# A change to a kernel

A Trainium2 kernel in Tile. Each change is traced through the code before it is run; then its result is given, and at the end why.

## The inputs

From the reference program:

~~~python
D_MODEL = 2048
BATCH = 1
SEQ = 256
DEPTH = 1
DEC_BATCH = 8
DEC_SEQ = 4
PAST_LEN = 2048
PAGE_SIZE = 128
N_MEM = 256
EPS = 1e-6
D_INNER = D_MODEL
SSD_HEAD_DIM = 64
SSD_HEADS = D_INNER // SSD_HEAD_DIM
D_STATE = 128
N_GROUPS = 4
HEADS_PER_GROUP = SSD_HEADS // N_GROUPS
SSD_CONV = 4
CONV_DIM = D_INNER + 2 * N_GROUPS * D_STATE
SSD_CHUNK = 128
GLA_HEADS = 4
GLA_KEY_DIM = D_MODEL // 2
GLA_VAL_DIM = D_MODEL
GLA_HEAD_K = GLA_KEY_DIM // GLA_HEADS
GLA_HEAD_V = GLA_VAL_DIM // GLA_HEADS
GATE_RANK = 16
GATE_TAU = 16.0
GLA_CHUNK = 64
CROSS_HEADS = 4
CROSS_HEAD_DIM = D_MODEL // CROSS_HEADS
FFN_DIM = 5632
FFN_CONV = 3
IN_SIZES = (D_INNER, CONV_DIM, SSD_HEADS, GLA_KEY_DIM, GLA_KEY_DIM, GLA_VAL_DIM, GLA_VAL_DIM, GATE_RANK, D_MODEL, D_MODEL)
IN_DIM = D_INNER + CONV_DIM + SSD_HEADS + 2 * GLA_KEY_DIM + 2 * GLA_VAL_DIM + GATE_RANK + 2 * D_MODEL
kernel_name = "hybrid_ssd_gla_memx_convffn_step"
~~~

The reference program's inputs, by name, type and shape:

~~~text
x_prompt: float32 [1, 256, 2048]
x_sample: float32 [8, 4, 2048]
cache_mem_k: float32 [8, 256, 4, 512]
cache_mem_v: float32 [8, 256, 4, 512]
state_ssd_conv: float32 [8, 3, 3072]
state_ssd: float32 [8, 32, 64, 128]
state_gla: float32 [8, 4, 256, 512]
state_ffn_conv: float32 [8, 2, 11264]
mem_prompt: float32 [1, 256, 2048]
norm_mix: float32 [2048]
w_in: float32 [2048, 15408]
ssd_conv_w: float32 [4, 3072]
ssd_conv_b: float32 [3072]
ssd_dt_bias: float32 [32]
ssd_A_log: float32 [32]
ssd_D: float32 [32]
ssd_norm: float32 [2048]
w_ssd_out: float32 [2048, 2048]
w_gla_gate: float32 [16, 1024]
b_gla_gate: float32 [1024]
gla_norm: float32 [512]
w_gla_out: float32 [2048, 2048]
w_mix_out: float32 [2048, 2048]
norm_cross: float32 [2048]
norm_mem: float32 [2048]
w_cq: float32 [2048, 2048]
w_ck: float32 [2048, 2048]
w_cv: float32 [2048, 2048]
w_co: float32 [2048, 2048]
norm_ffn: float32 [2048]
w_up: float32 [2048, 11264]
ffn_conv_w: float32 [3, 11264]
ffn_conv_b: float32 [11264]
w_down: float32 [5632, 2048]
norm_final: float32 [2048]
~~~

## The kernel

This version passes the check below. Parts that the changes do not touch are left out, as marked.

~~~python
# ... lines 1 to 4 stand in the diff
from concourse._compat import with_exitstack
from concourse.masks import make_identity
F32 = mybir.dt.float32
F32R = mybir.dt.float32r
I32 = mybir.dt.int32
ACT = mybir.ActivationFunctionType
ALU = mybir.AluOpType
AX = mybir.AxisListType
PSUM = bass.MemoryType.PSUM
P = 128
D = 2048
KT = D // P
SEQ = 256
NB = 8
NL = 4
NS = NB * NL
T = SEQ + NS
# ... lines 22 to 34 left out
def hybrid_step(ctx: ExitStack, tc: tile.TileContext, I: dict, O: list):
    nc = tc.nc
    (y_p, y_s, o_pconv, o_pssd, o_pgla, o_pffn, o_pmk, o_pmv, o_sconv, o_sssd, o_sgla, o_sffn) = O
    V, S, G = nc.vector, nc.scalar, nc.gpsimd
    MM, TR = nc.tensor.matmul, nc.tensor.transpose
    def pool(name, bufs=1, **kw):
# ... lines 41 to 46 left out
    def acc_tile():
        return ps.tile([P, 512], F32, tag="acc", bufs=4, name="acc")
    def mm_tile():
        return ps.tile([P, 512], F32, tag="mm", bufs=3, name="mm")
    def la_tile():
        return ps.tile([P, 512], F32, tag="la", bufs=1, name="la")
    ident = const.tile([P, P], F32, name="ident")
    make_identity(nc, ident)
    ones = const.tile([P, P], F32, name="ones")
    V.memset(ones, 1.0)
# ... lines 57 to 60 left out
    V.tensor_tensor(fold4, ident[:, 0:NS], ident[:, NS:2 * NS], ALU.add)
    for q in (2, 3):
        V.tensor_tensor(fold4, fold4, ident[:, q * NS:(q + 1) * NS], ALU.add)
# ... lines 64 to 74 left out
    last_lo = [None]
# ... lines 76 to 79 left out
        last_lo[0] = V.tensor_tensor(lo, raw, hi, ALU.subtract)
# ... lines 81 to 83 left out
    def later(n, fn):
        due.append((loads_done[0] + n, fn))
        due.sort(key=lambda x: x[0])
# ... lines 87 to 103 left out
    def proj_w(load, ncol, X, nk, cons, N=T):
        nt = (ncol + P - 1) // P
        accs = [acc_tile() for _ in range(nt)]
        for k0 in range(0, nk, 4):
            kn = min(4, nk - k0)
            raw = load(k0, kn)
            for s0 in range(0, kn, 2):
                hi, lo = wsplit(raw[:, s0:s0 + 2, :])
                for j in range(nt):
                    m = min(P, ncol - j * P)
                    a = accs[j][0:m, 0:N]
                    cs = slice(j * P, j * P + m)
                    for k in range(2):
                        xh, xl = X(k0 + s0 + k)
                        MM(a, hi[:, k, cs], xh, start=(k0 + s0 + k == 0), stop=False)
                        MM(a, hi[:, k, cs], xl, start=False, stop=False)
                    for k in range(2):
                        xh, xl = X(k0 + s0 + k)
                        MM(a, lo[:, k, cs], xh, start=False, stop=(k0 + s0 + k == nk - 1))
# ... lines 123 to 127 left out
    def proj(w, c0, ncol, X, nk, cons, row0=0):
        def load(k0, kn):
            return wload(w[row0 + k0 * P:row0 + (k0 + kn) * P, c0:c0 + ncol].rearrange("(k p) n -> p k n", p=P))
        return proj_w(load, ncol, X, nk, cons)
    def run(*gens):
        for g in gens:
            for _ in g:
                pass
    def chain(*gens):
        for g in gens:
            yield from g
    def weave(main, bg, n_main, n_bg):
        done = 0
        for i, _ in enumerate(main):
            while done < (i + 1) * n_bg // n_main:
                if next(bg, STOP) is STOP:
                    break
                done += 1
        run(bg)
    def split_from(hi, lo, src, scale):
        S.activation(hi, src, ACT.Identity, scale=scale)
        V.scalar_tensor_tensor(lo, src, scale, hi, ALU.mult, ALU.subtract)
    def split(hi, lo, src):
        S.copy(hi, src)
        V.tensor_tensor(lo, src, hi, ALU.subtract)
    def diag(blk, src):
        f = blk.rearrange("p b t -> p (b t)")
        V.tensor_copy(bass.AP(f.tensor, f.offset, [list(f.ap[0]), [NS + NL, NB], [1, NL]]),
                      src.rearrange("p (b l) -> p b l", l=NL))
# ... lines 157 to 160 left out
    def halves(alloc, name):
        ts = [alloc(f"{name}{i}") for i in range(2)]
        def at(k, n=None):
            t, o = ts[k // 8], k % 8
            if n is None:
                return t[:, o, :], t[:, 8 + o, :]
            return t[:, o:o + n, :], t[:, 8 + o:8 + o + n, :]
# ... lines 168 to 176 stand in the diff
        return a
    def rstd_from(pl, ssq, n, four=False):
        r = pl.tile([P, T], F32, tag="rstd", bufs=1, name="rstd")
        S.activation(r, ssq, ACT.Ln, scale=1.0 / n, bias=epsc[:, 1:2] if four else epsc[:, 0:1])
        S.activation(r, r, ACT.Exp, scale=-0.5)
        return r
# ... lines 183 to 185 left out
    G.affine_select(causal, ones, pattern=[[1, P]], compare_op=ALU.is_ge, fill=0.0, base=0, channel_multiplier=-1)
# ... lines 187 to 189 left out
    bsel = p1.tile([NS, NB, NL], F32, name="bsel")
    G.affine_select(bsel, ones[0:NS, 0:NS], pattern=[[-4, NB], [0, NL]], compare_op=ALU.is_ge, fill=0.0, base=0,
                    channel_multiplier=1)
    G.affine_select(bsel, bsel, pattern=[[4, NB], [0, NL]], compare_op=ALU.is_ge, fill=0.0, base=3, channel_multiplier=-1)
    bmask = p1.tile([P, NB], F32, name="bmask")
# ... lines 195 to 207 left out
    elcol = p1.tile([P, KT, NB], F32, name="elcol")
    scst = p1.tile([P, 24, 24], F32, name="scst")
    rg = p1.tile([P, 4], F32, name="rg")
    cdm = p1.tile([P, NB, NS], F32, name="cdm")
# ... lines 212 to 214 left out
    qdm = p1.tile([P, 2, NB, NS], F32, name="qdm")
    for z in (cdm, att, ats, atsl.bitcast(F32), qdm, lr3.bitcast(F32), gw3.bitcast(F32), dtbd):
        G.memset(z, 0.0)
# ... lines 218 to 225 left out
    X = halves(bigr, "xn")
    with pool("p0") as p0:
# ... lines 228 to 230 left out
        V.tensor_copy(bsel_rep, bsel.rearrange("p b l -> p (b l)").unsqueeze(1).to_broadcast([NS, 4, NS]))
        bsel_rep = bsel_rep.rearrange("p r t -> p (r t)")
        smask = p0.tile([NS, NS], F32, name="smask")
        G.affine_select(smask, causal[0:NS, 0:NS], pattern=[[-4, NB], [0, NL]], compare_op=ALU.is_ge, fill=0.0, base=0,
                        channel_multiplier=1)
        irep = p0.tile([NS, 4, NS], F32, name="irep")
        V.tensor_copy(irep, ident[0:NS, 0:NS].unsqueeze(1).to_broadcast([NS, 4, NS]))
        gm_f = p0.tile([P, P], F32, name="gm_f")
        G.affine_select(gm_f, causal, pattern=[[-64, 2], [0, 64]], compare_op=ALU.is_ge, fill=0.0, base=0,
                        channel_multiplier=1)
        V.tensor_copy(gmask, gm_f)
        vrow = p0.tile([P, P], F32, name="vrow")
        mrow = p0.tile([KT, P], F32, name="mrow")
        mt = p0.tile([P, 2, D], F32, tag="rows", name="mt")
# ... lines 245 to 250 stand in the diff
        def mem_prep(k):
# ... lines 252 to 257 stand in the diff
            n = r.shape[1]
            v = p0.tile([P, 3], F32, tag="rv", bufs=2, name="rv")[:, 0:n]
            q = p0.tile([P, 3], F32, tag="rq", bufs=2, name="rq")[:, 0:n]
            V.tensor_scalar(v, r, 1.0 / D, EPS, ALU.mult, ALU.add)
            last_root[0] = S.activation(r, v, ACT.Sqrt)
            V.reciprocal(r, r)
# ... lines 264 to 267 left out
        mrs = p0.tile([P, 2], F32, name="mrs")
        def mem_proj(w, hd, dst, prep=None):
            def feed():
                for k0 in range(0, KT, 2):
                    src = w[k0 * P:(k0 + 2) * P, 512 * hd:512 * hd + 512].rearrange("(k p) n -> p k n", p=P)
                    if prep is not None and k0 == 0:
# ... lines 274 to 280 stand in the diff
                        mem_load(nc.sync, 256 * k0, 256 * k0 + 512)
                        if k0 == 4:
                            mem_load(nc.sync, 1536, 2048)
                    for k in range(2):
                        if prep is not None:
                            prep(k0 + k)
# ... lines 287 to 297 stand in the diff
                    MM(accs[m], mn_hi[:, kk, ms_], hi[:, 0, :], start=(kk == 0), stop=False)
                    MM(accs[m], mn_lo[:, kk, ms_], hi[:, 0, :], start=False, stop=False)
                for m in range(2):
                    ms_ = slice(m * P, (m + 1) * P)
                    MM(accs[m], mn_hi[:, kk, ms_], lo[:, 0, :], start=False, stop=(kk == KT - 1))
                yield
            if prep is not None:
                V.tensor_reduce(mrs, mss, AX.X, ALU.add)
                root(mrs)
            t = p0.tile([P, 2, 512], F32, tag="mp", bufs=2, name="mp")
            for m in range(2):
# ... lines 309 to 318 stand in the diff
                i, q = kk // 2 % 2, kk // 4
                S.activation(sq, mt[:, i, q * 512:(q + 1) * 512], ACT.Square, accum_out=mss[:, i, q:q + 1])
        with tc.manual_schedule(engines={mybir.EngineType.PE, mybir.EngineType.Activation, mybir.EngineType.DVE,
                                        mybir.EngineType.SP}):
            wm = mm_tile()
            for _ in range(8):
                MM(wm[:, 0:P], ones, ones, start=True, stop=True)
            run(mem_proj(I["w_ck"], 0, o_pmk, prep_mem))
        xp = p0.tile([P, 2, D], F32, tag="rows", name="xp")
        xs = p0.tile([P, D], F32, name="xs")
        G.memset(xs, 0.0)
        xts = [xp[:, 0, :], xp[:, 1, :], xs]
        G.dma_start(out=dtb, in_=I["ssd_dt_bias"].unsqueeze(1))
        G.dma_start(out=alog, in_=I["ssd_A_log"].unsqueeze(1))
        r = 0
        for nm, n in names:
            G.dma_start(out=vrow[r:r + n, :], in_=I[nm].rearrange("(t p) -> t p", p=P))
            vofs[nm] = (r, n)
            r += n
        crow = p0.tile([96, P], F32, name="crow")
        G.dma_start(out=crow, in_=I["ssd_conv_w"].rearrange("k (t p) -> (k t) p", p=P))
        drow = p0.tile([P, 2 * KT], F32, name="drow")
        G.dma_start(out=drow, in_=I["ssd_D"].unsqueeze(0).to_broadcast([P, 2 * KT]))
        srow = p0.tile([96, 6, P], F32, name="srow")
        for q in range(6):
# ... lines 344 to 359 stand in the diff
            a = mm_tile()
            TR(a[:, 0:r], vrow[0:r, :], ident[0:r, 0:r])
            TR(a[:, 128:224], crow, ident[0:96, 0:96])
            yield
            V.tensor_copy(vcol[:, 0:r], a[:, 0:r])
            V.tensor_scalar(scw, a[:, 128:224], 0.5, None, ALU.mult)
# ... lines 366 to 373 left out
            for i in range(3):
                V.tensor_scalar(dg[:, i, :], ident, ss[:, i:i + 1], None, ALU.mult)
            yield
            a = mm_tile()
            MM(a[:, 0:T], ones, dg.rearrange("p c t -> p (c t)")[:, 0:T], start=True, stop=True)
            V.tensor_copy(rtok, a[:, 0:T])
        rtok = p0.tile([P, T], F32, name="rtok")
        def x_prep():
            gx = vec("norm_mix")
            for k in range(KT):
                a = mm_tile()
                for i, xt in enumerate(xts):
                    TR(a[:, i * P:(i + 1) * P], xt[:, k * P:(k + 1) * P], ident)
                if k % 2 == 0:
                    xf = p0.tile([P, 2, T], F32, tag="xf", bufs=3, name="xf")
                S.copy(xf[:, k % 2, :], a[:, 0:T])
# ... lines 390 to 393 left out
                split_from(*X(k), xr, gx[:, k:k + 1])
                yield
            for q in range(2):
                a = mm_tile()
                for i in range(3):
                    TR(a[:, i * 96:(i + 1) * 96], srow[:, 3 * q + i, :], ident[0:96, 0:96])
# ... lines 400 to 402 left out
            MM(a[:, 0:NB], bsel_rep, ident[0:NS, 0:NS].rearrange("p (b l) -> p b l", l=NL)[:, :, 0], start=True, stop=True)
            V.tensor_copy(bmask, a[:, 0:NB])
# ... lines 405 to 408 left out
        weave(mem_proj(I["w_cv"], 0, o_pmv), x_norm(), KT, 18)
        weave(chain(mem_proj(I["w_ck"], 1, o_pmk), mem_proj(I["w_cv"], 1, o_pmv)), x_prep(), 2 * KT - 2, 19)
# ... lines 411 to 496 left out
    pa = pa_cm.__enter__()
    def a4(name):
        return pa.tile([P, 4, T], F32, tag="a4", bufs=4, name=name)
    def b2(name):
        return pa.tile([P, 512], F32, tag="b2", bufs=10, name=name)
    def r2(name):
        return pa.tile([P, 512], F32R, tag="r2", bufs=3, name=name)
    def c4(shape, name):
        return pa.tile(shape, F32, tag="c4", bufs=6, name=name)
    def e2(name):
        return pa.tile([P, 2, T], F32, tag="e2", bufs=7, name=name)
    def th_tile():
        return pa.tile([P, T], F32, tag="th", bufs=2, name="th")
# ... lines 510 to 524 left out
        S.activation(out, a, ACT.Identity, scale=scw[:, 72 + ct:73 + ct], bias=vcol[:, cb_o + ct:cb_o + ct + 1])
# ... lines 526 to 543 left out
        S.activation(th, a, ACT.Tanh, scale=0.5)
# ... lines 545 to 550 left out
    def stack_r(dst, src):
        S.copy(dst, src)
        for q in (1, 3):
            rows = slice(q * NS, (q + 1) * NS)
# ... lines 555 to 559 left out
    def ssd_proj(g, out):
        xsT = a4("xsT")
        cache = pa.tile([P, 1, 27, 4], F32, tag="cache", bufs=2, name="cache")
        for j2 in range(2):
# ... lines 564 to 567 left out
        late.append(lambda cache=cache: conv_cache(cache, 512 * g))
        if g % 2 == 0:
            bcp = [e2("bc") for _ in range(2)]
            cache = pa.tile([P, 2, 27, 2], F32, tag="cache", bufs=2, name="cache")
# ... lines 572 to 579 left out
        for j2 in range(2):
# ... lines 581 to 588 left out
    def ssd_scan(g, xsT, sz):
# ... lines 590 to 658 left out
        for u in range(3):
            if u < 2:
                m = c4([P, 4, SEQ], "m")
                ea = b2("ea").rearrange("p (r n) -> p r n", n=P)
                for w in range(2):
                    ab, rr = abs_[2 * u + w], slice(2 * w, 2 * w + 2)
                    for r in range(2):
                        h = h0 + 4 * u + 2 * w + r
                        for c in range(2):
                            S.activation(m[:, 2 * w + r, c * P:(c + 1) * P], ab[:, r, c * P:(c + 1) * P], ACT.Relu,
                                         scale=-1.0, bias=tokc[:, c, 32 + h:33 + h])
# ... lines 670 to 678 left out
            if prev is not None:
                uu, pm, pea = prev
                a = mm_tile()
                for w in range(2):
                    o = w * SEQ
                    for s in range(3):
                        for e in range(2):
                            q = 2 * w + e
                            hs = slice((4 * uu + q) * 64, (4 * uu + q + 1) * 64)
                            rows = slice(64 * e, 64 * e + 64)
# ... lines 689 to 707 left out
        S.activation(mss, mss, ACT.Exp, scale=-1.0)
# ... lines 709 to 732 left out
        for q in range(NB // 2):
            sin = sins[q]
            if q % 2 == 0:
                bblk = r2("bblk").rearrange("p (b n) -> p b n", n=P)
                V.tensor_tensor(bblk, bst.unsqueeze(1).to_broadcast([P, 4, P]),
                                bmask[:, 2 * q:2 * q + 4].unsqueeze(2).to_broadcast([P, 4, P]), ALU.mult)
            for e in range(2):
                a = mm_tile()
                for t in range(4):
                    TR(a[:, t * P:(t + 1) * P], sin[:, e, t * P:(t + 1) * P], ident)
                st = b2("st")
                S.copy(st, a)
                sts.append(st)
# ... lines 746 to 762 left out
            for e in range(2):
                later(2, lambda q=q, e=e: nc.sync.dma_start(
                    out=o_sssd[2 * q + e, h0:h0 + 8].rearrange("(t e) x n -> (e x) t n", e=2),
                    in_=sins[q][:, e, :].rearrange("p (t n) -> p t n", n=P)))
        ys = b2("ys")
        V.tensor_tensor(heads(ys), heads(ysi[0]), hb(eas[:, h0:h0 + 8], P), ALU.mult)
        for r in range(2):
            q, c = slice(NS * r, NS * r + NS), slice(256 * r, 256 * r + 256)
            V.tensor_tensor(ys[q, c], ys[q, c], ysa[0][q, c], ALU.add)
        us = b2("us").rearrange("p (t l) -> p t l", l=P)[:, :, 0:NS]
        V.tensor_tensor(us, xsT[:, :, SEQ:T], dcol[:, 4 * g:4 * g + 4].unsqueeze(2).to_broadcast([P, 4, NS]), ALU.mult)
# ... lines 774 to 780 left out
        acc = pa.tile([P, T], F32, tag="sq", bufs=1, name="sqa")
        for t in range(4):
            if t == 0:
                S.activation(acc, sz[:, t, :], ACT.Square)
            else:
                s = th_tile()
                S.activation(s, sz[:, t, :], ACT.Square)
                V.tensor_tensor(acc, acc, s, ALU.add)
        yield
# ... lines 790 to 796 stand in the diff
        if n % 2 == 0:
            pairs.append(big.tile([P, KT, T], F32R, tag="bigf", bufs=1, name="un"))
        un = pairs[-1][:, 8 * (n % 2):8 * (n % 2) + 8, :]
        for t in range(4):
            V.tensor_tensor(u[:, t, :], u[:, t, :], rstd, ALU.mult)
# ... lines 802 to 804 left out
        fin.append(un)
    def mo_tile(name):
        return pa.tile([P, 2, T], F32, tag="mo", bufs=4, name=name)
    def out_proj(n, take, j2s=range(KT // 2)):
        w = I["w_ssd_out"] if n < 2 else I["w_gla_out"]
        for j2 in j2s:
            yield from proj(w, 256 * j2, 256, paired(pairs[n]), 8, take(j2), row0=1024 * (n % 2))
    def to_dram(dst, j2, fn):
        m = []
        def cons(j, a):
            if j == 0:
                m.append(mo_tile("mo"))
# ... lines 817 to 820 left out
    def gate(o, dst, j2s):
        for j2 in j2s:
            yield from proj(I["w_in"], o + 256 * j2, 256, X, KT,
                            to_dram(dst, j2, lambda m, a: S.activation(m, a, ACT.Tanh, scale=0.5)))
    def first_half(n, dst):
        return out_proj(n, lambda j2: to_dram(dst, j2, lambda m, a: S.copy(m, a)))
    def gated_a():
        got = []
        def load(j2):
# ... lines 830 to 832 left out
            got.append(ts)
        for j2 in range(2):
            later(1 + j2, lambda j2=j2: load(j2))
        def take(j2):
            def cons(j, a):
                m, g = got[j2]
                V.tensor_tensor(m[:, j, :], a, m[:, j, :], ALU.add)
                V.scalar_tensor_tensor(m[:, j, :], g[:, j, :], 1.0, m[:, j, :], ALU.add, ALU.mult)
                if j == 1:
                    later(2, lambda: nc.sync.dma_start(out=mg_d[:, 2 * j2:2 * j2 + 2, :], in_=m))
                    if j2 + 2 < KT // 2:
                        later(3, lambda: load(j2 + 2))
            return cons
        return out_proj(1, take)
    def gla_proj(h, out):
        vT, sr = a4("vT"), a4("sr")
        for j2 in range(2):
            def consv(j, a, j2=j2):
                S.copy(vT[:, 2 * j2 + j, :], a)
            yield from proj(I["w_in"], O_V + 512 * h + 256 * j2, 256, X, KT, consv)
        for j2 in range(2):
            def consr(j, a, j2=j2):
                silu2(a, sr[:, j2 * 2 + j, :])
            yield from proj(I["w_in"], O_R + 512 * h + 256 * j2, 256, X, KT, consr)
        eb, qe, ke, kd = e2("eb"), e2("qe"), e2("ke"), e2("kd")
        kde = pa.tile([P, 2, 2, 64], F32, tag="kde", bufs=1, name="kde")
# ... lines 859 to 903 left out
        for _ in proj(I["w_in"], O_K + 256 * h, 256, X, KT, consk):
# ... lines 905 to 908 left out
    def gla_scan(h, eb, qe, ke, kd, kde, vT, sr):
        sq = pa.tile([P, T], F32, tag="sq", bufs=1, name="sqa")
# ... lines 911 to 1003 left out
        MM(osa, atsl, vst, start=True, stop=False)
# ... lines 1005 to 1035 left out
    def start(n):
        kind, i = units[n]
        got = []
# ... lines 1039 to 1041 left out
        for _ in range(n):
# ... lines 1043 to 1048 left out
    for n in range(8):
# ... lines 1050 to 1052 left out
        if n in (2, 4, 6):
            half = first_half(0, ma_d) if n == 2 else gated_a() if n == 4 else first_half(2, mb_d)
            parts = [steps(nxt, 12), half, nxt]
# ... lines 1056 to 1059 left out
        weave(chain(*parts), scan, N_MAIN[n], N_BG[n])
# ... lines 1061 to 1063 left out
    pb = ctx.enter_context(pool("pb"))
    def bigr2(name):
        return pb.tile([P, KT, T], F32R, tag="bigr2", bufs=2, name=name)
    mx = halves(bigr2, "mx")
# ... lines 1068 to 1070 left out
    def load_b(j2):
        ts = [pc.tile([P, 2, T], F32, tag="mbg", bufs=9, name=x) for x in ("mb", "mg", "gb")]
        for t, d in zip(ts, (mb_d, mg_d, gb_d)):
            if j2 < 7 or d is not gb_d:
                G.dma_start(out=t, in_=d[:, 2 * j2:2 * j2 + 2, :])
        gated.append(ts)
    order = [7] + list(range(7))
    for j2 in order[:3]:
        load_b(j2)
    g7 = gated[0][2]
    run(proj(I["w_in"], O_GB + 256 * 7, 256, X, KT,
             lambda j, a: S.activation(g7[:, j, :], a, ACT.Tanh, scale=0.5)))
    def gated_b(j2):
        n = order.index(j2)
        def cons(j, a):
# ... lines 1086 to 1089 left out
            split_from(*mx(2 * j2 + j), m, 0.5)
# ... lines 1091 to 1094 left out
    def load_x(j2):
        m = pc.tile([P, 2, T], F32, tag="hx", bufs=3, name="hx")
        G.dma_start(out=m, in_=x_d[:, 2 * j2:2 * j2 + 2, :])
        hx.append(m)
    for j2 in range(3):
        load_x(j2)
    run(out_proj(3, gated_b, order))
    def sq_add(acc, ht, t):
        if t == 0:
            S.activation(acc, ht, ACT.Square)
        else:
            sq = pb.tile([P, T], F32, tag="sq", bufs=2, name="sq")
            S.activation(sq, ht, ACT.Square)
            V.tensor_tensor(acc, acc, sq, ALU.add)
    def added(ht, t, a, gcol, out, acc):
        V.tensor_tensor(ht, a, ht, ALU.add)
# ... lines 1111 to 1117 stand in the diff
    acc = pb.tile([P, T], F32, tag="sqa", bufs=1, name="sqa")
    for j2 in range(KT // 2):
        def cons(j, a, j2=j2):
            added(hx[j2][:, j, :], 2 * j2 + j, a, vec("norm_cross"), hn, acc)
        run(proj(I["w_mix_out"], 256 * j2, 256, mx, KT, cons))
# ... lines 1123 to 1129 stand in the diff
    px = px_cm.__enter__()
    def x4(name):
        return px.tile([P, 2, 512], F32, tag="x4", bufs=5, name=name)
    def k4(name):
        return px.tile([P, 4, 256], F32, tag="k4", bufs=4, name=name)
    def r4(name):
        return px.tile([P, 4, 256], F32R, tag="r4", bufs=2, name=name)
    def q2(name):
        return px.tile([P, 2, 256], F32R, tag="q2", bufs=6, name=name)
    def v2(name):
        return r4(name).rearrange("p d m -> p (d m)").rearrange("p (m d) -> p m d", m=2)
    SC = 512 ** -0.5
    qsm = px.tile([P, 4, NS], F32, name="qsm")
    xq = px.tile([P, 16, 4, 48], F32, name="xq")
    pms = px.tile([P, 2, 4, 48], F32, name="pms")
    for z in (xq, pms):
        G.memset(z, 0.0)
    tmp = k4("tmp")
    same = tmp[:, 0, 0:NS].rearrange("p (g l) -> p g l", l=4)
    V.tensor_reduce(same, ident.rearrange("p (g i l) -> p g l i", i=4, l=4), axis=AX.X, op=ALU.add)
    fold = px.tile([P, NB, 4], F32, name="fold")
# ... lines 1151 to 1153 left out
    total = px.tile([P, NB, 4, 4], F32, name="total")
    V.tensor_copy(total, same.unsqueeze(2).to_broadcast([P, NB, 4, 4]))
    part = tmp[:, 1, 0:NS].rearrange("p (g i) -> p g i", i=4)
    V.tensor_reduce(part, ident.rearrange("p (g i l) -> p g i l", i=4, l=4), axis=AX.X, op=ALU.add)
    imask = px.tile([P, 4], F32, name="imask")
    V.tensor_reduce(imask, part.rearrange("p g i -> p i g"), axis=AX.X, op=ALU.add)
    def softmax(src, n, out):
        mx = px.tile([P, 1], F32, tag="mx", bufs=3, name="mx")
        V.tensor_reduce(mx[0:n], src, axis=AX.X, op=ALU.max)
        V.tensor_scalar(mx[0:n], mx[0:n], -SC, None, ALU.mult)
        sm = px.tile([P, 1], F32, tag="sm", bufs=3, name="sm")
        S.activation(out, src, ACT.Exp, scale=SC, bias=mx[0:n], accum_out=sm[0:n])
        V.reciprocal(sm[0:n], sm[0:n])
        V.tensor_scalar(out, out, sm[0:n], None, ALU.mult)
    def softmax_end(pr):
        rs = px.tile([P, 1], F32, tag="sm", bufs=3, name="rs")
        V.reciprocal(rs, pr[2][:, 1:2])
        pe = pr[3][:, 1, :].rearrange("p (i m) -> p i m", i=4)
        V.scalar_tensor_tensor(pe, pr[0].unsqueeze(1).to_broadcast([P, 4, 64]), rs,
                               imask.unsqueeze(2).to_broadcast([P, 4, 64]), ALU.mult, ALU.mult)
        return pe.rearrange("p i m -> p (i m)")
    def transpose_half(kv, d2):
        a = mm_tile()
        for d in range(2):
            for m in range(2):
                dd = 2 * d2 + d
                TR(a[:, d * 256 + m * P:d * 256 + (m + 1) * P], kv[:, m, dd * P:(dd + 1) * P], ident)
        return a.rearrange("p (d m) -> p d m", m=256)
    qps = []
    rc = []
    def q_proj(hd):
        qp = []
        qps.append(qp)
        for j2 in range(2):
            def cons(j, a, j2=j2):
# ... lines 1189 to 1220 stand in the diff
                MM(a[32 * i:32 * i + 32, e * P:(e + 1) * P], ident[:, 32 * e:32 * e + 32], qsm.rearrange("p d t -> p (d t)"),
                   start=True, stop=True)
        for i in range(4):
            r = slice(32 * i, 32 * i + 32)
# ... lines 1225 to 1306 stand in the diff
                TR(a[:, m * SEQ + l * P:m * SEQ + (l + 1) * P], prs[l][:, m * P:(m + 1) * P], ident)
        pTh = px.tile([P, 2, SEQ], F32R, tag="pTh", bufs=1, name="pTh")
# ... lines 1309 to 1330 stand in the diff
        yield
        a = mm_tile()
        for d in range(4):
            MM(a[:, d * NS:(d + 1) * NS], os_[:, d * P:(d + 1) * P], fold, start=True, stop=True)
        split(*(x[:, :, SEQ:T] for x in co(4 * hd, 4)),
              a[:, 0:4 * NS].rearrange("p (d l) -> p d l", l=NS))
        yield
    res = {}
    def out_cons(j2):
# ... lines 1340 to 1361 stand in the diff
    gfin = pf.tile([P, KT], F32, name="gfin")
    fst = pf.tile([P, FT // 4, 8, 16], F32, name="fst")
    hf = halves(bigr, "hf")
    h = bigf("h")
    for j2 in range(KT // 2):
        G.dma_start(out=h[:, 2 * j2:2 * j2 + 2, :], in_=h_d[:, 2 * j2:2 * j2 + 2, :])
    acc = pb.tile([P, T], F32, tag="sqa", bufs=1, name="sqa")
    res.update(h=h, hf=hf, acc=acc)
    frow = pf.tile([P, 5 + FT // 4, P], F32, name="frow")
    G.memset(frow[:, 0:5], 0.0)
    for i in range(5):
        src = I["ffn_conv_w"][i] if i < 3 else I["ffn_conv_b"] if i == 3 else I["norm_final"]
        G.dma_start(out=frow[0:88 if i < 4 else KT, i, :], in_=src.rearrange("(t p) -> t p", p=P))
    crows = I["state_ffn_conv"].rearrange("b k c -> (b k) c").rearrange("r (i q t p) -> i t r q p", i=2, t=4, p=P)
    for i in range(2):
        for t in range(4):
            r0 = 64 * i + 16 * t
            G.dma_start(out=frow[r0:r0 + 16, 5:], in_=crows[i, t])
    def ffn_cols():
        fs = fst.rearrange("p q t c -> p q (t c)")
        for i0 in range(0, 5 + FT // 4, 4):
            a = mm_tile()
            for i in range(i0, i0 + 4):
                TR(a[:, (i - i0) * P:(i - i0 + 1) * P], frow[:, i, :], ident)
            av = a.rearrange("p (a t) -> p a t", t=P)
            if i0 == 0:
                V.tensor_copy(fcol, av[:, :, 0:88])
            elif i0 == 4:
                V.tensor_copy(gfin, av[:, 0, 0:KT])
                V.tensor_copy(fs[:, 0:3], av[:, 1:4])
            else:
                V.tensor_copy(fs[:, i0 - 5:i0 - 1], av)
# ... lines 1394 to 1400 stand in the diff
    def ffn_conv(ct, a, out, st, cache):
        u = pf.tile([P, SEQ], F32, tag="fu", bufs=3, name="fu")
        sp = pf.tile([P, NB, 6], F32, tag="fsp", bufs=4, name="fsp")
        G.tensor_copy(sp[:, :, 0:2], st.rearrange("p (b k) -> p b k", k=2))
        V.tensor_tensor(u, a[:, 0:SEQ], rf[0][:, 0:SEQ], ALU.mult)
# ... lines 1406 to 1408 left out
        S.activation(out[:, 0:SEQ], u, ACT.Identity, scale=w2, bias=wb)
        S.copy(cache[:, 0:2], u[:, SEQ - 2:SEQ])
        S.copy(cache[:, 2:18].rearrange("p (b k) -> p b k", k=2), sp[:, :, 4:6])
# ... lines 1412 to 1417 left out
    def ffn_caches(todo):
        a = mm_tile()
        for i, (ch0, cache) in enumerate(todo):
            TR(a[0:72, i * P:(i + 1) * P], cache.rearrange("p c t -> p (c t)"), ident)
        n = len(todo)
        st = pf.tile([72, 4, P], F32, tag="fcs", bufs=2, name="fcs")
        S.copy(st[:, 0:n].rearrange("r n p -> r (n p)"), a[0:72, 0:n * P])
        for i, (ch0, cache) in enumerate(todo):
# ... lines 1426 to 1429 left out
    def ffn_up(b0, n):
        pr = bigr2("pr")
        todo = []
        for q0 in range(b0, b0 + n, 4):
# ... lines 1434 to 1436 left out
            for j2 in range(2):
                av = [pf.tile([P, T], F32, tag="av", bufs=4, name="av") for _ in range(2)]
# ... lines 1439 to 1441 left out
                def consg(j, a, j2=j2, av=av, st=st):
# ... lines 1443 to 1447 left out
                    kk = q0 - b0 + t
                    split(pr[:, kk, :], pr[:, BLK + kk, :], gv)
                c0 = (q0 + 2 * j2) * P
                run(proj(I["w_up"], c0, 256, hf, KT, consa))
                run(proj(I["w_up"], FF + c0, 256, hf, KT, consg))
            todo += [(q0 * P, ca), (FF + q0 * P, cg)]
        store.append(todo)
        return pr
    warm = pf.tile([P, 1], F32, name="warm")
    facc = pf.tile([P, T], F32, name="facc")
    def ffn_down(b0, n, pr, last):
        def X2(k):
            return pr[:, k, :], pr[:, BLK + k, :]
        while store:
            late.append(lambda todo=store.pop(0): ffn_caches(todo))
        for j2 in range(KT // 2):
# ... lines 1464 to 1482 left out
    rows = [(0, slice(0, P)), (P, slice(0, P)), (T - P, slice(P - NS, P))]
# ... lines 1484 to 1492 left out
    for i, (b0, n) in enumerate(blocks):
        pr = ffn_up(b0, n)
# ... lines 1495 to 1502 left out
    for i, (t0, _) in enumerate(rows):
        MM(b[:, i:i + 1], facc[:, t0:t0 + P], ones[:, 0:1], start=True, stop=True)
    V.tensor_copy(fr, b[:, 0:3])
    for i, (t0, _) in enumerate(rows):
# ... lines 1507 to 1509 left out
    S.activation(fr, fr, ACT.Sqrt, scale=1.0 / D, bias=epsc[:, 0:1])
    V.reciprocal(fr, fr)
    def scaled(eng, i, c0, c1):
        r = rows[i][1]
        src = yrow[i][r, c0:c1] if c1 <= 1536 else ybank[i][r, 0:512]
# ... lines 1515 to 1541 left out
def kernel(**inputs):
# ... lines 1543 to 1548 left out
    arrays, ins = {}, {}
    for name in _INS:
        a = _np.ascontiguousarray(inputs[name])
        arrays[f"in_{name}_dram"] = a
        ins[name] = nc.dram_tensor(f"in_{name}_dram", a.shape, _mybir.dt.from_np(a.dtype), kind="ExternalInput").ap()
# ... lines 1554 to 1559 left out
~~~

## The check

Each version is built for the chip and then run in the instruction-level simulator with its race detector on. The run must end, and the outputs must be finite and agree with the reference within bounds. A version can fail by a data race, a semaphore race, a deadlock, NaN or inf, wrong values, a read of memory that it has not written, or a refusal by the build. The simulator fills memory that was never written with NaN and refuses most reads of bytes that still belong to an earlier tile. Tile gives a tile its slot at its first write; tiles of one tag take their slots in the order in which the code first writes them, while other ready work may be reordered; a deadlock over slots is found when the kernel is built.

## Change 1, to the kernel above

~~~diff
--- before.py
+++ after.py
@@ -1,4 +1,4 @@
-from contextlib import ExitStack
+from contextlib import ExitStack, nullcontext
 import concourse.bass as bass
 import concourse.tile as tile
 from concourse import mybir
@@ -168,9 +168,11 @@
         return at
     def paired(u):
         return lambda k: (u[:, k % 4 + k // 4 * 8, :], u[:, 4 + k % 4 + k // 4 * 8, :])
-    def summed(tile, sq):
+    def parts_of(tile, sq):
         hl = [tile(x) for x in ("sqh", "sql")]
         split(*hl, sq)
+        return hl
+    def summed(hl):
         a = mm_tile()
         for i in range(2):
             MM(a[:, 0:T], ones.bitcast(F32R), hl[i], start=(i == 0), stop=(i == 1))
@@ -245,6 +247,7 @@
         def mem_load(eng, c0, c1):
             eng.dma_start(out=mt[:, :, c0:c1], in_=I["mem_prompt"][0, :, c0:c1].rearrange("(i p) c -> p i c", p=P))
         mem_load(S, 0, 256)
+        mem_load(S, 256, 512)
         S.dma_start(out=mrow, in_=I["norm_mem"].rearrange("(t p) -> t p", p=P))
         S.activation(epsc[:, 2:3], epsc[:, 0:1], ACT.Sqrt)
         gmem = p0.tile([P, KT], F32, name="gmem")
@@ -252,6 +255,10 @@
             a = acc_tile() if k % 2 else mm_tile()
             for i in range(2):
                 TR(a[:, i * P:(i + 1) * P], mt[:, i, k * P:(k + 1) * P], ident)
+            if k == 0:
+                g = mm_tile()
+                TR(g[:, 0:KT], mrow, ident[0:KT, 0:KT])
+                V.tensor_copy(gmem, g[:, 0:KT])
             split_from(mn_hi[:, k, :], mn_lo[:, k, :], a[:, 0:SEQ], gmem[:, k:k + 1])
         last_root = [None]
         def root(r):
@@ -274,7 +281,6 @@
                         raw = wp.tile([P, 2, 512], F32, tag="raw", bufs=RB, name="raw")
                         nc.sync.dma_start(out=raw[:, 0:1, :], in_=src[:, 0:1, :])
                         nc.sync.dma_start(out=raw[:, 1:2, :], in_=src[:, 1:2, :])
-                        mem_load(nc.sync, 256, 512)
                     else:
                         raw = wload(src)
                     if prep is not None and k0 in (2, 4):
@@ -287,11 +293,12 @@
                         yield wsplit(raw[:, k:k + 1, :])
             accs = [acc_tile() for _ in range(2)]
             ws = feed()
-            ready = [next(ws) for _ in range(3)] if prep is not None else []
+            ready = [next(ws) for _ in range(2)] if prep is not None else []
             for kk in range(KT):
-                w_ = next(ws, None)
-                if w_ is not None:
-                    ready.append(w_)
+                for _ in range(1 if prep is None or kk != 1 else 2):
+                    w_ = next(ws, None) if kk or prep is None else None
+                    if w_ is not None:
+                        ready.append(w_)
                 hi, lo = ready.pop(0)
                 for m in range(2):
                     ms_ = slice(m * P, (m + 1) * P)
@@ -309,10 +316,6 @@
                 S.activation(t[:, m, :], accs[m], ACT.Identity, scale=mrs[:, m:m + 1])
             G.dma_start(out=dst[0, :, hd, :].rearrange("(m p) d -> p m d", p=P), in_=t)
         def prep_mem(kk):
-            if kk == 0:
-                a = mm_tile()
-                TR(a[:, 0:KT], mrow, ident[0:KT, 0:KT])
-                V.tensor_copy(gmem, a[:, 0:KT])
             mem_prep(kk)
             if kk % 2:
                 sq = p0.tile([P, 512], F32, name="junk")
@@ -344,16 +347,17 @@
             G.dma_start(out=srow[:, q, :], in_=I["state_ssd_conv"].rearrange("b k c -> (b k) c")[
                 :, q * 512:(q + 1) * 512].rearrange("r (t p) -> t r p", p=P))
         G.dma_start(out=xs[0:NS], in_=I["x_sample"].rearrange("b l d -> (b l) d"))
-        for i in range(2):
-            G.dma_start(out=xp[:, i, :], in_=I["x_prompt"][0, i * P:(i + 1) * P, :])
+        for q in range(4):
+            cs = slice(q * 512, (q + 1) * 512)
+            later(3 + q, lambda cs=cs: nc.sync.dma_start(
+                out=xp[:, :, cs], in_=I["x_prompt"][0, :, cs].rearrange("(i p) c -> p i c", p=P)))
         def x_norm():
             sp4 = p0.tile([P, 3, 4], F32, name="sp4")
             ss = p0.tile([P, 3], F32, name="ss")
-            for i in (2, 0, 1):
-                for q in range(4):
-                    junk = p0.tile([P, 512], F32, name="junk")
-                    S.activation(junk, xts[i][:, q * 512:(q + 1) * 512], ACT.Square, accum_out=sp4[:, i, q:q + 1])
-                    yield
+            for i, q in [(2, q) for q in range(4)] + [(i, q) for q in range(4) for i in range(2)]:
+                junk = p0.tile([P, 512], F32, name="junk")
+                S.activation(junk, xts[i][:, q * 512:(q + 1) * 512], ACT.Square, accum_out=sp4[:, i, q:q + 1])
+                yield
             V.tensor_reduce(ss, sp4, AX.X, ALU.add)
             root(ss)
             yield
@@ -790,7 +794,9 @@
         yield from finish(sz, acc, vec("ssd_norm")[:, 4 * g:4 * g + 4], True)
     fin, pairs = [], []
     def finish(u, sq, gcol, four):
-        ssq = summed(lambda x: pa.tile([P, 512], F32R, tag="b2", bufs=10, name=x)[:, 0:T], sq)
+        hl = parts_of(lambda x: pa.tile([P, 512], F32R, tag="b2", bufs=10, name=x)[:, 0:T], sq)
+        yield
+        ssq = summed(hl)
         rstd = rstd_from(pa, ssq[:, 0:T], 512, four)
         yield
         n = len(fin)
@@ -1111,7 +1117,7 @@
         split_from(*out(t), ht, gcol[:, t:t + 1])
         sq_add(acc, ht, t)
     def rstd_of():
-        ssq = summed(lambda x: pb.tile([P, T], F32R, tag="sq", bufs=2, name=x), rst.pop())
+        ssq = summed(rst.pop())
         return rstd_from(pb, ssq[:, 0:T], D)
     rst = []
     hn = halves(bigr, "hn")
@@ -1123,7 +1129,7 @@
         G.dma_start(out=h_d[:, 2 * j2:2 * j2 + 2, :], in_=hx[j2])
         if j2 + 3 < KT // 2:
             load_x(j2 + 3)
-    rst.append(acc)
+    rst.append(parts_of(lambda x: pb.tile([P, T], F32R, tag="sq", bufs=2, name=x), acc))
     pc_cm.__exit__(None, None, None)
     co = halves(bigr2, "co")
     px_cm = pool("px")
@@ -1189,32 +1195,74 @@
                 if j == 0:
                     qp.append((q2("qh"), q2("ql")))
                 d = 2 * j2 + j
-                qs = px.tile([P, T], F32, tag="qs", bufs=2, name="qs")
-                V.tensor_tensor(qs, a, rc[0], ALU.mult)
-                split(qp[j2][0][:, j, :], qp[j2][1][:, j, :], qs[:, 0:SEQ])
-                S.copy(qsm[:, d, :], qs[:, SEQ:T])
+                qs = px.tile([P, SEQ], F32, tag="qs", bufs=2, name="qs")
+                V.tensor_tensor(qs, a[:, 0:SEQ], rc[0][:, 0:SEQ], ALU.mult)
+                V.tensor_tensor(qsm[:, d, :], a[:, SEQ:T], rc[0][:, SEQ:T], ALU.mult)
+                split(qp[j2][0][:, j, :], qp[j2][1][:, j, :], qs)
             yield from proj(I["w_cq"], 512 * hd + 256 * j2, 256, hn, KT, cons)
-    def mem_rows(src, name, eng=G):
-        t = x4(name)
-        eng.dma_start(out=t, in_=src.rearrange("(p m) d -> p m d" if name == "kc" else "(m p) d -> p m d", p=P))
+    last = [None]
+    def cache(out, src):
+        with tc.issue_after(last[0].ins) if last[0] is not None else nullcontext():
+            last[0] = G.dma_start(out=out, in_=src)
+    def rows_of(src, spread=False):
+        t = x4("kc" if spread else "vc")
+        cache(t, src.rearrange("(p m) d -> p m d" if spread else "(m p) d -> p m d", p=P))
         return t
-    def turn(kc, b):
+    def turn(kc):
         t = k4("kT").rearrange("p d m -> p (d m)")
-        V.transpose(t, kc.rearrange("p s d -> p (s d)"))
+        with tc.issue_after(last_lo[0].ins):
+            V.transpose(t, kc.rearrange("p s d -> p (s d)"))
         return t.rearrange("p (s x c) -> p x s c", s=2, c=32)
+    def keys(hd, b):
+        return rows_of(I["cache_mem_k"][b, :, hd, :], True)
+    ahead = {}
+    def prompt_keys(hd):
+        ahead[hd] = rows_of(o_pmk[0, :, hd, :])
     def attend(hd):
-        loads = [(I["cache_mem_k"][b, :, hd, :], "kc") for b in range(NB)]
-        loads.insert(4, (o_pmk[0, :, hd, :], "kp"))
-        if hd == 0:
-            loads = loads[4:]
-        loads.append((o_pmv[0, :, hd, :], "vp"))
-        loads += [(I["cache_mem_v"][b, :, hd, :], "vc") for b in range(4, NB)]
-        got = []
         vq = big.tile([P, 4, 2, 512], F32, tag="bigf", bufs=1, name="vq")
-        def rows():
-            while loads and len(got) < 4:
-                got.append(mem_rows(*loads.pop(0)))
-            return got.pop(0)
+        ssc = la_tile()
+        kc, kT, vc = [], [], []
+        def vals(b):
+            src = I["cache_mem_v"][b, :, hd, :]
+            if b < 4:
+                cache(vq[:, b], src.rearrange("(m p) d -> p m d", p=P))
+            else:
+                vc.append(rows_of(src))
+        def scores(q, half):
+            for x in range(8 * half, 8 * half + 8):
+                for j in (3, 2, 1, 0):
+                    MM(ssc[NS * j:NS * j + NS, 0:64], xq[:, x, j, 16 * q:16 * q + 32], kT[4 * q + j][:, 4 * (x % 4) + x // 4],
+                       start=(q == 0 and x == 0), stop=(q == 1 and x == 15))
+        def prompt_scores(l):
+            a = mm_tile()
+            ls = slice(l * P, (l + 1) * P)
+            for d in range(4):
+                qh, ql = (x[:, d % 2, ls] for x in qps[hd][d // 2])
+                MM(a[:, 0:256], qh, kh[:, d, :], start=(d == 0), stop=False)
+                MM(a[:, 0:256], qh, kl[:, d, :], start=False, stop=False)
+                MM(a[:, 0:256], ql, kh[:, d, :], start=False, stop=(d == 3))
+            return a
+        def prompt_softmax(a):
+            pp = px.tile([P, 256], F32, tag="prp", bufs=2, name="prp")
+            softmax(a[:, 0:256], P, pp)
+            return pp
+        def prompt_out(d):
+            a = mm_tile()
+            ds_ = slice(d * P, (d + 1) * P)
+            for m in range(2):
+                MM(a[:, 0:SEQ], vh[:, m, ds_], pTh[:, m, :], start=(m == 0), stop=False)
+                MM(a[:, 0:SEQ], vh[:, m, ds_], pTl[:, m, :], start=False, stop=False)
+                MM(a[:, 0:SEQ], vl[:, m, ds_], pTh[:, m, :], start=False, stop=(m == 1))
+            split(*(x[:, 0:SEQ] for x in co(4 * hd + d)), a[:, 0:SEQ])
+        kp = ahead.pop(hd)
+        for b in range(4):
+            kc.append(keys(hd, b))
+        vp = rows_of(o_pmv[0, :, hd, :])
+        kh, kl = r4("kTh"), r4("kTl")
+        for d2 in range(2):
+            a = transpose_half(kp, d2)
+            split(kh[:, 2 * d2:2 * d2 + 2, :], kl[:, 2 * d2:2 * d2 + 2, :], a)
+            yield
         a = mm_tile()
         for e in range(4):
             for i in (3, 2, 1, 0):
@@ -1225,82 +1273,21 @@
             for q in range(2):
                 S.copy(xq[r, :, :, 32 * q + 4 * i:32 * q + 4 * i + 4],
                        a[r].rearrange("p (x q j l) -> p q x j l", q=2, j=4, l=NL)[:, q])
-        ssc = la_tile()
-        kT = list(turned) if hd == 0 else []
-        def load_v(b):
-            G.dma_start(out=vq[:, b], in_=I["cache_mem_v"][b, :, hd, :].rearrange("(m p) d -> p m d", p=P))
-        def scores(q, half):
-            for x in range(8 * half, 8 * half + 8):
-                for j in (3, 2, 1, 0):
-                    MM(ssc[NS * j:NS * j + NS, 0:64], xq[:, x, j, 16 * q:16 * q + 32], kT[4 * q + j][:, 4 * (x % 4) + x // 4],
-                       start=(q == 0 and x == 0), stop=(q == 1 and x == 15))
-        for b in range(4):
-            if hd:
-                kT.append(turn(rows(), b))
-            load_v(b)
-            yield
-        kp = rows()
-        kh, kl = r4("kTh"), r4("kTl")
-        for d2 in range(2):
-            a = transpose_half(kp, d2)
-            split(kh[:, 2 * d2:2 * d2 + 2, :], kl[:, 2 * d2:2 * d2 + 2, :], a)
-            yield
-        for q in range(2):
-            for half in range(2):
-                scores(q, half)
-                yield
-            if q == 0:
-                for b in range(4, NB):
-                    kT.append(turn(rows(), b))
-                    yield
-        mxl = px.tile([P, 1], F32, tag="mx", bufs=3, name="mxl")
-        V.tensor_reduce(mxl, ssc[:, 0:64], axis=AX.X, op=ALU.max)
+        yield
         prs = []
         for l in range(2):
-            a = mm_tile()
-            ls = slice(l * P, (l + 1) * P)
-            for d in range(4):
-                qh, ql = (x[:, d % 2, ls] for x in qps[hd][d // 2])
-                MM(a[:, 0:256], qh, kh[:, d, :], start=(d == 0), stop=False)
-                MM(a[:, 0:256], qh, kl[:, d, :], start=False, stop=False)
-                MM(a[:, 0:256], ql, kh[:, d, :], start=False, stop=(d == 3))
-            if l == 0:
-                am = mm_tile()
-                TR(am[0:1, 0:P], mxl, ident)
-                mw = k4("mw")
-                mr = mw[0:1, 1, 0:32].rearrange("o (g l) -> o g l", l=4)
-                mw = mw[0:1, 0, 0:P].rearrange("o (g i l) -> o g i l", i=4, l=4)
-                V.tensor_reduce(mr, am[0:1, 0:P].rearrange("o (g i l) -> o g l i", i=4, l=4), axis=AX.X, op=ALU.max)
-                V.tensor_copy(mw, mr.unsqueeze(2).to_broadcast([1, NB, 4, 4]))
-            else:
-                pr = softmax_end(pr)
-            pp = px.tile([P, 256], F32, tag="prp", bufs=2, name="prp")
-            softmax(a[:, 0:256], P, pp)
-            prs.append(pp)
-            yield
-            if l == 0:
-                an = mm_tile()
-                MM(an[:, 0:1], mw.rearrange("o g i l -> o (g i l)"), ones[0:1, 0:1], start=True, stop=True)
-                mb = px.tile([P, 1], F32, tag="mx", bufs=3, name="mb")
-                V.tensor_scalar(mb, an[:, 0:1], -SC, None, ALU.mult)
-                pk = k4("pu")
-                pu = pk[:, 0, 0:64]
-                su = px.tile([P, 1], F32, tag="sm", bufs=3, name="su")
-                S.activation(pu.rearrange("p (c s) -> p s c", s=2), ssc[:, 0:64].rearrange("p (s c) -> p s c", s=2), ACT.Exp, scale=SC, bias=mb, accum_out=su)
-                yield
-                MM(an[:, 1:2], total.rearrange("p g i l -> p (g i l)"), su, start=True, stop=True)
-                pr = (pu, su, an, pk)
-                yield
-        vp = rows()
-        vh, vl = v2("vph"), v2("vpl")
-        split(vh, vl, vp)
-        a = mm_tile()
-        for m in range(2):
-            TR(a[:, m * P:(m + 1) * P], pr[:, m * P:(m + 1) * P], ident)
-        for q in range(2):
-            V.tensor_copy(pms.rearrange("p m j x -> p (m j) x")[:, :, 32 * q:32 * q + 16],
-                          a[:, 0:2 * P].rearrange("p (y q x) -> p q y x", q=2, x=16)[:, q])
-        yield
+            a = prompt_scores(l)
+            if l:
+                kT.append(turn(kc[1]))
+            yield
+            prs.append(prompt_softmax(a))
+            kT.append(turn(kc[2 * l]))
+            yield
+        kT.append(turn(kc[3]))
+        for b in range(4, NB):
+            kc.append(keys(hd, b))
+            if b % 2:
+                vals(b // 2 - 2)
         a = mm_tile()
         for m in range(2):
             for l in range(2):
@@ -1309,22 +1296,69 @@
         pTl = px.tile([P, 2, SEQ], F32R, tag="pTl", bufs=1, name="pTl")
         split(pTh.rearrange("p m l -> p (m l)"), pTl.rearrange("p m l -> p (m l)"), a)
         yield
+        for half in range(2):
+            scores(0, half)
+            yield
+        for b in range(4, NB):
+            kT.append(turn(kc[b]))
+            if b == 7:
+                vh, vl = v2("vph"), v2("vpl")
+                split(vh, vl, vp)
+            yield
+        for b in range(4, NB):
+            vals(b)
+            if b % 2:
+                vals(b // 2)
+        if hd < 3:
+            prompt_keys(hd + 1)
+        for half in range(2):
+            scores(1, half)
+            yield
+        mxl = px.tile([P, 1], F32, tag="mx", bufs=3, name="mxl")
+        V.tensor_reduce(mxl, ssc[:, 0:64], axis=AX.X, op=ALU.max)
+        prompt_out(0)
+        yield
+        am = mm_tile()
+        TR(am[0:1, 0:P], mxl, ident)
+        mw = k4("mw")
+        mr = mw[0:1, 1, 0:32].rearrange("o (g l) -> o g l", l=4)
+        mw = mw[0:1, 0, 0:P].rearrange("o (g i l) -> o g i l", i=4, l=4)
+        V.tensor_reduce(mr, am[0:1, 0:P].rearrange("o (g i l) -> o g l i", i=4, l=4), axis=AX.X, op=ALU.max)
+        V.tensor_copy(mw, mr.unsqueeze(2).to_broadcast([1, NB, 4, 4]))
+        yield
+        an = mm_tile()
+        MM(an[:, 0:1], mw.rearrange("o g i l -> o (g i l)"), ones[0:1, 0:1], start=True, stop=True)
+        mb = px.tile([P, 1], F32, tag="mx", bufs=3, name="mb")
+        V.tensor_scalar(mb, an[:, 0:1], -SC, None, ALU.mult)
+        pk = k4("pu")
+        pu = pk[:, 0, 0:64]
+        su = px.tile([P, 1], F32, tag="sm", bufs=3, name="su")
+        S.activation(pu.rearrange("p (c s) -> p s c", s=2), ssc[:, 0:64].rearrange("p (s c) -> p s c", s=2), ACT.Exp,
+                     scale=SC, bias=mb, accum_out=su)
+        yield
+        prompt_out(1)
+        yield
+        MM(an[:, 1:2], total.rearrange("p g i l -> p (g i l)"), su, start=True, stop=True)
+        pr = softmax_end((pu, su, an, pk))
+        yield
+        prompt_out(2)
+        yield
+        a = mm_tile()
+        for m in range(2):
+            TR(a[:, m * P:(m + 1) * P], pr[:, m * P:(m + 1) * P], ident)
+        for q in range(2):
+            V.tensor_copy(pms.rearrange("p m j x -> p (m j) x")[:, :, 32 * q:32 * q + 16],
+                          a[:, 0:2 * P].rearrange("p (y q x) -> p q y x", q=2, x=16)[:, q])
+        yield
+        prompt_out(3)
+        yield
         osa = la_tile()
-        vcs = [vq[:, b] for b in range(4)] + [rows() for _ in range(4)]
+        vcs = [vq[:, b] for b in range(4)] + vc
         for q in (1, 0):
             for m in range(2):
                 for j in (3, 2, 1, 0):
                     MM(osa[NS * j:NS * j + NS, :], pms[:, m, j, 16 * q:16 * q + 32], vcs[4 * q + j][:, m, :],
                        start=(q == 1 and m == 0), stop=(q == 0 and m == 1))
-        yield
-        for d in range(4):
-            a = mm_tile()
-            ds_ = slice(d * P, (d + 1) * P)
-            for m in range(2):
-                MM(a[:, 0:SEQ], vh[:, m, ds_], pTh[:, m, :], start=(m == 0), stop=False)
-                MM(a[:, 0:SEQ], vh[:, m, ds_], pTl[:, m, :], start=False, stop=False)
-                MM(a[:, 0:SEQ], vl[:, m, ds_], pTh[:, m, :], start=False, stop=(m == 1))
-            split(*(x[:, 0:SEQ] for x in co(4 * hd + d)), a[:, 0:SEQ])
             yield
         os_ = k4("os").rearrange("p d m -> p (d m)")[:, 0:512]
         S.copy(os_, osa)
@@ -1340,22 +1374,11 @@
         return lambda j, a: added(res["h"][:, 2 * j2 + j, :], 2 * j2 + j, a, vec("norm_ffn"), res["hf"], res["acc"])
     wo = [proj(I["w_co"], 256 * j2, 256, co, KT, out_cons(j2)) for j2 in range(KT // 2)]
     late.append(lambda: rc.append(rstd_of()))
-    first = []
-    for b in range(4):
-        later(5 + b, lambda b=b: first.append(mem_rows(I["cache_mem_k"][b, :, 0, :], "kc", nc.sync)))
-    turned = []
-    def ahead():
-        for i in range(10):
-            yield
-        for b in range(4):
-            yield
-            with tc.issue_after(last_lo[0].ins):
-                turned.append(turn(first[b], b))
-            yield
-    weave(q_proj(0), ahead(), 16, 18)
+    prompt_keys(0)
+    run(q_proj(0))
     for hd in range(4):
         main = q_proj(hd + 1) if hd < 3 else chain(steps(wo[0], 6), steps(wo[1], 6))
-        weave(main, attend(hd), 16 if hd < 3 else 12, 28)
+        weave(main, attend(hd), 16 if hd < 3 else 12, 27)
     px_cm.__exit__(None, None, None)
     pf = ctx.enter_context(pool("pf"))
     fcol = pf.tile([P, 4, 88], F32, name="fcol")
@@ -1394,7 +1417,7 @@
     run(*wo[:5])
     late.append(ffn_cols)
     run(*wo[5:])
-    rst.append(acc)
+    rst.append(parts_of(lambda x: pb.tile([P, T], F32R, tag="sq", bufs=2, name=x), acc))
     rf = []
     late.append(lambda: rf.append(rstd_of()))
     store = []
~~~

### Trace

1. Hunks in order.
 - The import gains `nullcontext`.
 - `summed` is split into `parts_of` and `summed(hl)`.
 - Columns 256:512 of `mt` move to the Scalar queue.
 - The `gmem` transpose moves into `mem_prep(0)` with an extra tile of tag `mm`.
 - `ready` starts with 2 entries.
 - `xp` (tag `rows`) is loaded in four column quarters through `later(3 + q, ...)` on sync; `x_norm` walks quarters in a new order.
 - `finish` gains a yield.
 - The `sq` tiles of `pb` are written early.
 - `qs` shrinks to SEQ and `qsm` is written by VectorE.
 - `attend` is reordered over tags `x4`(5), `k4`(4), `r4`(2), `q2`(6), `mm`(3), `la`(1) and `vq`.
 - The `ahead` generator goes away, and the background count becomes 27.

2. `mem_prep(0)`: does `split_from` read `gmem` before its write? `TR(g[:, 0:KT], mrow, ident[0:KT, 0:KT])` and the copy precede it. The live `mm` tiles are `a` and `g`, two of three. `prep_mem(1)` squares `mt[:, 0, 0:512]`; both halves 0:256 and 256:512 are now issued on S before the block. Closed.

3. `ready` with prep: two entries (k=0,1). At kk=0 nothing is fetched and 0 is popped. At kk=1 items 2 and 3 are fetched and 1 is popped. At kk=2 item 4 is fetched and 2 is popped. At kk=13 item 15 is fetched, and kk=14 and 15 pop 14 and 15. Without prep one is fetched and one popped per trip. The list is never empty at a pop.

4. `xp`: are all quarters written, in program order, before `x_norm` reads them? The readers are woven by `weave(mem_proj(I["w_cv"], 0, o_pmv), x_norm(), KT, 18)`. After main yield i, the background has taken `(i + 1) * 18 // 16` steps. Step s runs the s-th `S.activation`:
 - Steps 1-4 read xs.
 - Steps 5,6 read quarter 0.
 - Steps 7,8 read quarter 1.
 - Steps 9,10 read quarter 2.
 - Steps 11,12 read quarter 3.

5. The writers: `feed` calls `wload(src)` once per two kk, at k0 = 0, 2, 4, so load L comes at kk = 2(L-1). `later(n, fn)` keys on `loads_done[0] + n`. The body of `wload` is left out. The removed code offers a calibration. `later(5 + b)` fed `turned`, whose turns came at i = 10, 12, 14, 15, when `q_proj(0)` (two yields per load) had made 6, 7, 8, 8 loads. The required counts were 5, 6, 7, 8. One count per `wload`, fired on reaching the number, fits exactly.

6. Run by hand.
 - i=4: 90//16 = 5 steps, 3 loads made, so quarter 0 has fired and step 5 is served.
 - i=6: 126//16 = 7 steps, 4 loads made, so quarter 1 has fired and step 7 is served.
 - i=7: 144//16 = 9 steps. Loads made are k0 = 0, 2, 4, 6, which is 4. Step 9 is (i=0, q=2) and reads `xts[0][:, 1024:1536]`, but that DMA is keyed to load 5, which comes at kk=8.
 - i=9: 180//16 = 11 steps and 5 loads. Step 11 reads quarter 3, keyed to load 6 at kk=10.

7. What do those reads meet? `xp` shares tag `rows` with `mt` and got its slot at the quarter 0 write. Its columns 1024:1536 have no writer when the square is traced, so Tile has no earlier write to order it after. The bytes still belong to `mt`, or were never written. The later DMA is ordered only as a write after this read. The simulator refuses such a read. Could the left-out lines 405-408 raise the load count? They would have to call `wload`; nothing printed shows it.

8. `attend`, tag `x4`: kp, kc0-3 fill five slots. vp needs kp, released by `transpose_half`; kc4-7 need the four turns, which come first in code. vc4-7 and the next kp need vp and kc4-7, whose splits and turns precede them. The gpsimd chain through `last[0]` follows that same order, so no cycle appears.

9. `k4`: the turn order is kc0, kc1 (l=1), kc2, kc3, matching `kT[4 * q + j]`. kT4-7 follow both halves of `scores(0, ...)`. `r4`: vph and vpl follow the last `prompt_scores`. Values: b=5 and 7 give `vals(0)`, `vals(1)`, and later `vals(2)`, `vals(3)`; 4-7 fill `vc`. All eight are present before osa.

10. `qsm`: its read now follows two yields. It falls in background step 3, at main i=1 (54//16 = 3), while `q_proj(hd + 1)` writes `qsm` only after seven of its first projection's eight yields. The head's own values are read. The third pair of `q2` tiles for the next head is written after the score reads at background steps 4 and 6.

11. `an` spans `prompt_out(1)`. The second start clears only bits, as the Trainium skill's PSUM page states, and the first column was already consumed into `mb`. It holds one of three `mm` slots. `la`: `osa` follows the last read of `ssc`.

12. `parts_of` for `pb` fills both `sq` slots until `summed`; `sq_add` has ended before it and restarts after `rstd_of` runs as late work. In `finish`, the two `b2` tiles live over one yield; the other holders are partly left out, so this stays open but minor.

13. Weighing: the attention reorder closes on the printed order of writes and releases. The prompt load does not: on the one-count-per-load reading, the ninth background step reads quarter 2 of `xp` one main step before its DMA is traced, and this is fixed by program order, not by timing. The forecast is a refused read of bytes that hold no data of `xp`. The remaining doubt is the hidden body of `wload`.

Verdict before the run: it reads memory that it has not written, or goes out of bounds (chance of passing: 30 in 100).

### Result

The version read memory that it had not written, or went out of bounds.

~~~text
RuntimeError: Attempt to read data for sbuf tensor xp_467 (id: 102) accessed memory that's potentially conflicting with
  - mt_153 (line 246, id: 47)
~~~

## Trying a fix

Steps 6 and 7 found this: `xp_467` shares tag `rows` with `mt_153`, and the ninth background step reads `xp` columns 1024:1536 after 4 loads, while `later(3 + q, ...)` keys them to load 5. Quarter 3 is likewise late. The writers must be keyed earlier; keeping the quarter order of `x_norm`.

~~~diff
--- before.py
+++ after.py
@@ -350,5 +350,5 @@
         for q in range(4):
             cs = slice(q * 512, (q + 1) * 512)
-            later(3 + q, lambda cs=cs: nc.sync.dma_start(
+            later(1 + q, lambda cs=cs: nc.sync.dma_start(
                 out=xp[:, :, cs], in_=I["x_prompt"][0, :, cs].rearrange("(i p) c -> p i c", p=P)))
         def x_norm():
~~~

Quarters 0 to 3 are now keyed to loads 1 to 4, at kk = 0, 2, 4, 6, while their first reads come at i = 4, 6, 7, 9. Each write is traced at least one main step before its read. The first DMA waits on sync for `mt`, whose readers all stand earlier, so no cycle appears. Remaining risk is the hidden body of `wload` and a fault in the reordered attention that the first one hid. Chance of passing: 80 in 100.

The patched version passed the check.

The run confirms that quarters keyed to loads 1 to 4 precede their reads; it does not show how late a key may be, nor test each hunk alone, and the patched version was not run on a chip. The patch cures the fault and keeps the four pieces on sync. It gives up part of their delay: each is queued two loads earlier. It rests on step 5's inference about the left-out `wload`.

## Why change 1 failed

The check's rule decides: the simulator refuses most reads of bytes that still belong to an earlier tile, this `S.activation`'s among them, and a DMA traced after a read cannot serve it. Before the change both halves of `xp` were written by `G.dma_start` ahead of `x_norm` in program order. A chip would be harmed (not run): the sum of squares would take memory-prompt data, and the prompt normalization would be wrong.

The trace in hindsight. The trace's forecast was right. Steps 5 to 7 decided it, and their numbers recount correctly.

Step 10 is false in "the third pair of `q2` tiles for the next head": each head makes two pairs, the six slots hold three, and it is the next head's second pair that reuses slots of the head whose attention still runs.

Step 5 rested on the left-out body of `wload` and step 7 on unseen lines; the runs agree with both readings. Step 5's "fits exactly" holds only for the last load, 8 against 8; the other three had one to spare. Step 12 left the `b2` holders open; the patched version keeps that code, and it passes.

To carry over. When a load is cut into pieces issued by a load counter while a woven generator reads them, tabulate for each piece the main trip of its DMA and of its first read. Check the last pieces as well as the first, because the two rates differ.
